# A change to a kernel

A Trainium2 kernel in Tile. Each change is traced through the code before it is run; then its result is given, and at the end why.

## The inputs

From the reference program:

~~~python
D_MODEL = 1024
BATCH = 1
SEQ = 2048
DEPTH = 1
D_PLE = 256
GRID_W = 64
D_NA = D_MODEL // 2
NA_HEADS = 8
NA_HEAD_DIM = D_NA // NA_HEADS
NA_WIN_H = 8
NA_WIN_W = 16
NA_QBLOCK_W = 16
NA_KBLOCK_W = 32
NA_BIAS_H = 2 * NA_WIN_H - 1
NA_BIAS_W = 2 * NA_WIN_W - 1
D_ML = D_MODEL - D_NA
ML_HEADS = 4
ML_HEAD_DIM = D_ML // ML_HEADS
ML_CONV = 5
ML_CHUNK = 128
N_GATES = 4 * ML_HEADS
D_IN = 3 * D_NA + 4 * D_ML + N_GATES
D_MIX = D_NA + D_ML
N_GROUPS = 4
EXPERTS_PER_GROUP = 8
N_EXPERTS = N_GROUPS * EXPERTS_PER_GROUP
TOP_K = 2
D_EXPERT = 512
MOE_BLOCK = 128
EPS = 1e-6
NEG_INF = -1e30
kernel_name = 'hybrid_na2d_mlstm_hmoe_encoder'
_drawn_inputs = setup_inputs
def setup_inputs(seed: int = 0) -> dict:
    key = jax.random.key(seed)
    ks = jax.random.split(key, 26)
    f32 = jnp.float32
    def nrm(k, shape, scale):
        return jax.random.normal(k, shape, f32) * scale
    def gain(k, shape):
        return 1.0 + nrm(k, shape, 0.02)
    f_bias = jnp.linspace(3.0, 6.0, ML_HEADS, dtype=f32)
    b_gate = jnp.concatenate([
        nrm(ks[2], (DEPTH, ML_HEADS), 0.1),
        f_bias + nrm(ks[3], (DEPTH, ML_HEADS), 0.1),
        nrm(ks[4], (DEPTH, ML_HEADS), 0.1),
        f_bias + nrm(ks[5], (DEPTH, ML_HEADS), 0.1)], axis=-1)
    return {
        'x': nrm(ks[0], (BATCH, SEQ, D_MODEL), 1.0),
        'p': nrm(ks[1], (DEPTH, BATCH, SEQ, D_PLE), 1.0),
        'w_in': nrm(ks[6], (DEPTH, D_MODEL, D_IN), D_MODEL ** -0.5),
        'b_gate': b_gate,
        'conv_w': nrm(ks[7], (DEPTH, ML_CONV, 2 * D_ML), ML_CONV ** -0.5),
        'conv_b': nrm(ks[8], (DEPTH, 2 * D_ML), 0.02),
        'rpb': nrm(ks[9], (DEPTH, NA_HEADS, NA_BIAS_H, NA_BIAS_W), 0.1),
        'g_na': gain(ks[10], (DEPTH, D_NA)),
        'g_ml': gain(ks[11], (DEPTH, D_ML)),
        'w_out': nrm(ks[12], (DEPTH, D_MIX, D_MODEL), D_MIX ** -0.5),
        'g_mix': gain(ks[13], (DEPTH, D_MODEL)),
        'g_moe': gain(ks[14], (DEPTH, D_MODEL)),
        'w_route_group': nrm(ks[15], (DEPTH, D_MODEL, N_GROUPS), D_MODEL ** -0.5),
        'b_route_group': nrm(ks[16], (DEPTH, N_GROUPS), 0.01),
        'w_route_expert': nrm(ks[17], (DEPTH, D_MODEL, N_EXPERTS), D_MODEL ** -0.5),
        'b_route_expert': nrm(ks[18], (DEPTH, N_EXPERTS), 0.01),
        'w_exp_gate': nrm(ks[19], (DEPTH, N_EXPERTS, D_MODEL, D_EXPERT), D_MODEL ** -0.5),
        'w_exp_up': nrm(ks[20], (DEPTH, N_EXPERTS, D_MODEL, D_EXPERT), D_MODEL ** -0.5),
        'w_exp_down': nrm(ks[21], (DEPTH, N_EXPERTS, D_EXPERT, D_MODEL), D_EXPERT ** -0.5),
        'g_ple': gain(ks[22], (DEPTH, D_MODEL)),
        'w_ple': nrm(ks[23], (DEPTH, D_PLE, D_MODEL), D_PLE ** -0.5),
        'w_ple_gate': nrm(ks[24], (DEPTH, D_MODEL, D_MODEL), D_MODEL ** -0.5),
        'g_final': gain(ks[25], (D_MODEL,)),
    }
def setup_inputs(seed=0):
    import zlib
    import numpy as np
    out = dict(_drawn_inputs(seed))
    spreads = {}
    factors = {'conv_b': 5.146,
     'g_na': 8.677,
     'g_ml': 16.028,
     'b_route_group': 29.642,
     'b_route_expert': 15.853,
     'g_ple': 64.0,
     'g_final': 7.855,
     'g_moe': 4.965}
    for name, (base, spread) in spreads.items():
        noise = np.random.default_rng([zlib.crc32(name.encode()), seed]).standard_normal(out[name].shape)
        drawn = base * np.exp(spread * noise) if base else spread * noise
        out[name] = jnp.asarray(drawn.astype(out[name].dtype))
    for name, factor in factors.items():
        out[name] = (out[name] * factor).astype(out[name].dtype)
    return out
~~~

## The kernel

This version passes the check below. Parts that the changes do not touch are left out, as marked.

~~~python
import math
from contextlib import ExitStack
import concourse.bass as bass
import concourse.tile as tile
from concourse import mybir
from concourse._compat import with_exitstack
F32 = mybir.dt.float32
R32 = mybir.dt.float32r
BF16 = mybir.dt.bfloat16
I32 = mybir.dt.int32
AF = mybir.ActivationFunctionType
OP = mybir.AluOpType
AX = mybir.AxisListType
PSUM = bass.MemoryType.PSUM
DRAM = bass.MemoryType.DRAM
S = 2048
D = 1024
EPS = 1e-6
NEG = -1e30
CONV = 5
def bcast_rows(ap, n, parts=128, off=0):
    return bass.AP(tensor=ap.tensor, offset=ap.offset + off, ap=[[0, parts], [1, n]])
@with_exitstack
def kernel_body(
    ctx: ExitStack, tc: tile.TileContext,
    x, p, w_in, b_gate, conv_w, conv_b, rpb, g_na, g_ml, w_out, g_mix, g_moe,
    w_route_group, b_route_group, w_route_expert, b_route_expert,
    w_exp_gate, w_exp_up, w_exp_down, g_ple, w_ple, w_ple_gate, g_final,
    na_hot, na_bad, out, stop=99,
):
# ... lines 31 to 33 left out
    w_in = w_in[0]
    dpool = ctx.enter_context(tc.tile_pool(name="scratch", bufs=1, space=DRAM))
    cpool = ctx.enter_context(tc.tile_pool(name="consts", bufs=1))
    q_s = dpool.tile([8, 128, S], F32, name="q_s")
    kh_s = dpool.tile([8, 64, S], F32, name="kh_s")
    kl_s = dpool.tile([8, 64, S], F32, name="kl_s")
    v_s = dpool.tile([S, 512], F32, name="v_s")
    qk_s = dpool.tile([1024, S], F32, name="qk_s")
    vm_s = dpool.tile([S, 512], F32, name="vm_s")
    so_s = dpool.tile([S, 512], F32, name="so_s")
# ... lines 44 to 47 left out
    y_s = dpool.tile([2 * S + NT * 128, D], F32, name="y_s")
    ji = cpool.tile([128, 128], I32, name="ji")
    nc.gpsimd.iota(ji, pattern=[[1, 128]], base=0, channel_multiplier=-1)
    ident = cpool.tile([128, 128], F32, name="ident")
    nc.vector.tensor_scalar(ident, ji, 0.0, None, op0=OP.is_equal)
# ... lines 53 to 56 left out
    def tok(c):
        return slice(c * 128, c * 128 + 128)
    def rsqrt(pool, ss, n, w):
# ... lines 60 to 67 left out
        for _ in range(3):
# ... lines 69 to 76 left out
    def rms_scale(pool, src, n, sq):
        ss = pool.tile([128, 1], F32, name="ss")
        nc.scalar.activation(sq, src, AF.Square, accum_out=ss)
        return rsqrt(pool, ss, n, 1)
    def split(hi, lo, src, sc=1.0):
        nc.scalar.activation(hi, src, AF.Copy, scale=sc)
        if sc == 1.0:
            nc.vector.tensor_tensor(lo, src, hi.bitcast(F32), op=OP.subtract)
        else:
            nc.vector.scalar_tensor_tensor(lo, src, sc, hi.bitcast(F32), op0=OP.mult, op1=OP.subtract)
    def sb(stack, name, bufs, side=None):
        return stack.enter_context(tc.tile_pool(name=name, bufs=bufs, side=side, reuse_waits="tile"))
    def psb(stack, name, bufs):
        return stack.enter_context(tc.tile_pool(name=name, bufs=bufs, space=PSUM, reuse_waits="tile"))
    RW = 1088
    rp_s = dpool.tile([8, 128, RW], F32, name="rp_s")
    yn_s = dpool.tile([S, 512], F32, name="yn_s")
    nm_s = dpool.tile([128, 128], F32, name="nm_s")
    wi_s = dpool.tile([128, 128], F32, name="wi_s")
    kn_s = dpool.tile([S, 512], F32, name="kn_s")
    cb_s = dpool.tile([16, 128, 516], F32, name="cb_s")
    h_s = dpool.tile([S, D], F32, name="h_s")
    t_s = dpool.tile([S, D], F32, name="t_s")
# ... lines 100 to 106 stand in the diff
    dcb = cpool.tile([128, 8, 16], F32, name="dcb")
    logit = cpool.tile([128, 16, 36], F32, name="logit")
    rev = cpool.tile([128, 128], F32, name="rev")
    ones = cpool.tile([128, 128], F32, name="ones")
    def gate_prep(gp, gps):
        j2 = gp.tile([128, 128], I32, name="j2", tag="g_b")
        nc.gpsimd.iota(j2, pattern=[[1, 128]], base=-127, channel_multiplier=1)
        nc.vector.tensor_scalar(rev, j2, 0.0, None, op0=OP.is_equal)
        nc.vector.memset(ones, 1.0)
        def T(nm, tag=None):
            return gp.tile([128, 128], F32, name=nm, tag=tag or nm)
        def P(shape):
            return gps.tile(shape, F32, name="gps", tag="mm")
        def local(src, nm):
            ps = P([128, 128])
            v = src.rearrange("p d h c -> p (d h c)")
            nc.tensor.matmul(ps[0:64], v[:, 0:64], ident, start=True, stop=True)
            nc.tensor.matmul(ps[64:128], v[:, 64:128], rev, start=True, stop=True)
            t = T(nm)
            nc.vector.tensor_copy(t, ps)
            return t
# ... lines 128 to 131 left out
        nc.scalar.activation(e, e, AF.Exp, scale=-1.0)
        z = T("g_z")
        nc.vector.tensor_scalar(z, e, 2.0, None, op0=OP.add)
        nc.vector.reciprocal(z, z)
# ... lines 136 to 151 left out
        pr = P([1, 2, 128])
        nc.tensor.matmul(pr[:, 0, :], cm, ident, start=True, stop=True)
        nc.tensor.matmul(pr[:, 1, :], b[:, 127:128], ident, start=True, stop=True)
        row = gp.tile([1, 2, 8, 16], F32, name="g_row")
        nc.vector.tensor_copy(row.rearrange("p a b c -> p a (b c)"), pr)
# ... lines 157 to 171 left out
        nc.scalar.activation(wi, nm, AF.Exp, bias=mc)
        ws = T("g_ws", "g_p")
        nc.scalar.activation(ws, u, AF.Exp, bias=nm[:, 127:128])
        gd = T("g_gd", "li")
        nc.vector.tensor_tensor(gd, b, M, op=OP.add)
        nc.scalar.activation(gd, gd, AF.Exp, scale=-1.0)
        dg = T("g_dg", "lf")
        nc.vector.tensor_scalar(dg, ident, wi[:, 127:128], None, op0=OP.mult)
        ps = P([128, 128])
        nc.tensor.matmul(ps, ones, dg, start=True, stop=True)
        nc.vector.tensor_copy(dcb.rearrange("p g c -> p (g c)"), ps)
        def turned(src):
            ps = P([128, 128])
            nc.tensor.transpose(ps, src, ident)
            t = gp.tile([128, 128], F32, name="g_t", bufs=2)
            nc.vector.tensor_copy(t, ps)
            return t
        for src, dst in ((u, u_c), (ws, ws_c), (gd, gd_c)):
            t = turned(src)
            ps = P([128, 64])
            nc.tensor.matmul(ps, rev, t[:, 64:128], start=True, stop=True)
            dv = dst.rearrange("p g c -> p (g c)")
            nc.vector.tensor_copy(dv[:, 0:64], t[:, 0:64])
            nc.vector.tensor_copy(dv[:, 64:128], ps)
        for src, dst in ((nm, nm_s), (wi, wi_s)):
            t = turned(src)
            ps = P([128, 128])
            nc.tensor.matmul(ps[64:128], t[:, 64:128], rev, start=True, stop=True)
            nc.vector.tensor_copy(src[64:128], ps[64:128])
            nc.sync.dma_start(dst, src)
    def na_phase(wk, psc):
        v_r = v_s.rearrange("(r c) d -> r c d", c=64)
# ... lines 204 to 284 stand in the diff
                                        axis=AX.X, op=OP.add)
            r = rsqrt(wk, ss.rearrange("p a b -> p (a b)"), 64, 16)
            rv = r.rearrange("p (a o) -> p a o", o=1).to_broadcast([128, 16, 64])
            ov = o_all.rearrange("p a (b d) -> p (a b) d", d=64)
            nc.vector.tensor_tensor(ov, ov, rv, op=OP.mult)
            g_ = gna[:, hg * 256:hg * 256 + 256].rearrange("p (o d) -> p o d", o=1).to_broadcast([128, 4, 256])
            nc.gpsimd.tensor_tensor(o_all, o_all, g_, op=OP.mult)
# ... lines 292 to 302 stand in the diff
        cw = epool.tile([128, CONV, 8], F32, name="cw", bufs=1)
        cb_ = epool.tile([128, 8], F32, name="cb_", bufs=1)
# ... lines 305 to 315 stand in the diff
        aT = {}
        def norm_block(xpool, ptp, b):
            hi = apool.tile([128, 8, 512], R32, name="a_hi", tag="a_hi")
            lo = apool.tile([128, 8, 512], R32, name="a_lo", tag="a_lo")
            aT[b] = (hi, lo)
            for t in range(4):
                r0 = b * 512 + t * 128
                xt = xpool.tile([128, D], F32, name="xt")
                nc.sync.dma_start(xt, x[r0:r0 + 128, :])
                xn = xpool.tile([128, D], F32, name="xn")
                r = rms_scale(xpool, xt, D, xn)
                nc.vector.scalar_tensor_tensor(xn, xt, r, gm, op0=OP.mult, op1=OP.mult)
                for k0 in (0, 4):
                    tp = ptp.tile([128, 4, 128], F32, name="tp")
                    for k in range(4):
                        nc.tensor.transpose(tp[:, k, :], xn[:, (k0 + k) * 128:(k0 + k + 1) * 128], ident)
                    split(hi[:, k0:k0 + 4, t * 128:(t + 1) * 128], lo[:, k0:k0 + 4, t * 128:(t + 1) * 128], tp)
        def col_group(W, ct, b):
            hi, lo = aT[b]
# ... lines 335 to 344 stand in the diff
            hi, lo = aT[b]
            ps = pmm.tile([128, 512], F32, name="mm")
# ... lines 347 to 355 stand in the diff
            for ct in range(2):
                h0 = u * 4 + ct * 2
                ps = col_group(W, ct, b)
                eh = pool.tile([128, 512], R32, name="eh")
                el = pool.tile([128, 512], R32, name="el")
                if is_k:
                    split(eh, el, ps)
                else:
                    perm = "p (c i j) -> p i c j"
                    split(eh.rearrange(perm, c=4, i=8), el.rearrange(perm, c=4, i=8),
                          ps.rearrange("p (i c j) -> p i c j", c=4, i=8))
                tk = slice(b * 512, b * 512 + 512)
                for j in range(2):
                    pr = slice(j * 64, j * 64 + 64)
                    dh, dl = (kh_s[h0 + j], kl_s[h0 + j]) if is_k else (q_s[h0 + j, 0:64], q_s[h0 + j, 64:128])
                    nc.scalar.dma_start(dh[:, tk], eh.bitcast(F32)[pr])
                    nc.gpsimd.dma_start(dl[:, tk], el.bitcast(F32)[pr])
        def do_v(W, u, b):
            for t in range(4):
                ps = row_group(W, 256, b, t)
                ev = epool.tile([128, 512], F32, name="ev")
                nc.scalar.activation(ev[:, :256], ps[:, :256], AF.Copy)
                r0 = b * 512 + t * 128
                nc.scalar.dma_start(v_s[r0:r0 + 128, u * 256:u * 256 + 256], ev[:, :256])
        def do_vog(W, u, b):
            c0 = u * 260
            for t in range(4):
                ps = row_group(W, 260, b, t)
                ev = epool.tile([128, 512], F32, name="ev")
                tt = b * 4 + t
                nv = max(0, min(512 - c0, 260))
                no = max(0, min(1024 - c0, 260)) - nv
                if nv:
                    nc.scalar.activation(ev[:, :nv], ps[:, :nv], AF.Copy)
                    nc.scalar.dma_start(vm_s[tok(tt), c0:c0 + nv], ev[:, :nv])
                if no:
                    oc = c0 + nv - 512
# ... lines 393 to 401 left out
        def do_mqk(W, u, b):
            for ct in range(2):
                c = u * 2 + ct
                z = epool.tile([128, 520], F32, name="z")
                o0 = 2 if b == 0 else 4
                if b == 0:
                    nc.vector.memset(z[:, 0:2], 0.0)
                else:
                    nc.vector.tensor_copy(z[:, 0:4], tail[:, c, :])
                if b == 3:
                    nc.vector.memset(z[:, 516:518], 0.0)
                ps = col_group(W, ct, b)
                nc.scalar.activation(z[:, o0:o0 + 512], ps, AF.Copy)
                if b < 3:
                    nc.vector.tensor_copy(tail[:, c, :], z[:, o0 + 508:o0 + 512])
                n = (510, 512, 512, 514)[b]
                t0 = 0 if b == 0 else b * 512 - 2
                acc = epool.tile([128, 520], F32, name="acc")
                nc.scalar.activation(acc[:, :n], z[:, 0:n], AF.Identity, bias=cb_[:, c:c + 1], scale=cw[:, 0, c:c + 1])
                for j in range(1, CONV):
                    nc.vector.scalar_tensor_tensor(acc[:, :n], z[:, j:j + n], cw[:, j, c:c + 1], acc[:, :n],
                                                   op0=OP.mult, op1=OP.add)
                nc.scalar.activation(z[:, :n], acc[:, :n], AF.Sigmoid)
                sc = 128.0 ** -0.5 if c < 4 else 1.0
                nc.vector.scalar_tensor_tensor(acc[:, :n], acc[:, :n], sc, z[:, :n], op0=OP.mult, op1=OP.mult)
                nc.gpsimd.dma_start(qk_s[c * 128:c * 128 + 128, t0:t0 + n], acc[:, :n])
        with ExitStack() as p0:
            xpool = sb(p0, "a_x", 2)
            ptp = psb(p0, "a_tp", 2)
            gm = xpool.tile([128, D], F32, name="gm", bufs=1)
            nc.sync.dma_start(gm, bcast_rows(g_mix, D))
            def unit(kind, u):
                if kind == "q":
                    return load_w(u * 256, 256, 0.125), lambda W, b: do_qk(W, u, b, xpool, False)
                if kind == "k":
                    return load_w(512 + u * 256, 256), lambda W, b: do_qk(W, u, b, xpool, True)
                if kind == "v":
                    return load_w(1024 + u * 256, 256), lambda W, b: do_v(W, u, b)
                if kind == "g":
                    return load_w(2560 + u * 260, 260), lambda W, b: do_vog(W, u, b)
                return load_w(1536 + u * 256, 256), lambda W, b: do_mqk(W, u, b)
            def run(units, blocks):
                us = [unit(*u) for u in units]
                for b in blocks:
                    for W, f in us:
                        f(W, b)
            norm_block(xpool, ptp, 0)
            Wq = unit("q", 0)
            norm_block(xpool, ptp, 1)
            nc.sync.dma_start(gml, bcast_rows(g_ml, 512))
            for j in range(CONV):
                nc.sync.dma_start(cw[:, j, :], conv_w[0, j].rearrange("(c p) -> p c", p=128))
            nc.sync.dma_start(cb_, conv_b[0].rearrange("(c p) -> p c", p=128))
            rt = xpool.tile([8, 26, 32], F32, name="xt")
            nc.vector.memset(rt, 0.0)
            nc.sync.dma_start(rt[:, 5:20, 0:31], rpb[0])
            for i in range(8):
                nc.sync.dma_start(bass.AP(tensor=rp_s.tensor, offset=rp_s.offset + i * (16 * RW + 32),
                                          ap=[[128 * RW, 8], [RW + 1, 16], [1, 832]]),
                                  rt.rearrange("h (o a) b -> h o (a b)", o=1).to_broadcast([8, 16, 832]))
            for b in (0, 1):
                Wq[1](Wq[0], b)
            for u in (("q", 1), ("k", 0), ("k", 1), ("v", 0), ("v", 1), ("g", 0), ("g", 1), ("g", 2), ("g", 3),
                      ("m", 0), ("m", 1)):
                run([u], (0, 1))
            run([("m", 2), ("m", 3)], (0, 1))
            norm_block(xpool, ptp, 2)
            norm_block(xpool, ptp, 3)
            run([("q", 0), ("q", 1)], (2, 3))
            for u in (("k", 0), ("k", 1), ("v", 0), ("v", 1)):
# ... lines 472 to 487 stand in the diff
    for k in range(8):
        raw = wopool.tile([128, D], F32, name="wo_raw", bufs=1)
        nc.sync.dma_start(raw, w_out[0, k * 128:(k + 1) * 128, :])
        hi = wopool.tile([128, D], R32, name="wo_hi", bufs=8)
        lo = wopool.tile([128, D], R32, name="wo_lo", bufs=8)
        split(hi, lo, raw)
        his.append(hi)
        los.append(lo)
    if stop <= 2:
        return
    with ExitStack() as ph:
        lc = sb(ph, "l_c", 1)
        lw = sb(ph, "l_w", 2)
        pqk = psb(ph, "l_qk", 1)
        pnd = psb(ph, "l_nd", 2)
        pst = psb(ph, "l_st", 1)
        pmm = psb(ph, "l_mm", 3)
        ptp = psb(ph, "l_tp", 1)
        mk = []
        for d, op in ((0, OP.is_lt), (1, OP.is_gt)):
            m = lc.tile([128, 1, 128], F32, name=f"mk{d}")
            nc.vector.tensor_scalar(m[:, 0, :], ji, 0.0, NEG, op0=op, op1=OP.mult)
            mk.append(m.to_broadcast([128, 4, 128]))
# ... lines 511 to 521 left out
        def new_state(d, cc, C, kn, v1):
            vw = lw.tile([128, 4, 129], F32, name="vw")
            wv = ws_c[:, d * 4:d * 4 + 4, cc:cc + 1]
            nc.gpsimd.tensor_tensor(vw, v1, wv.to_broadcast([128, 4, 129]), op=OP.mult)
# ... lines 526 to 541 left out
        for c in range(15, -1, -1):
# ... lines 543 to 546 left out
            for h in range(4):
                nc.tensor.transpose(ps[:, h, :], kT[:, h, :], ident)
            kn = lw.tile([128, 4, 128], F32, name="kn")
            nc.scalar.activation(kn, ps, AF.Copy)
# ... lines 551 to 554 left out
        def attend(c, C):
# ... lines 556 to 568 left out
            for d in range(2):
                cc = c if d == 0 else 15 - c
                bc = lw.tile([128, 4, 128], F32, name="bc")
                nc.sync.dma_start(bc, bass.AP(tensor=nm_s.tensor, offset=nm_s.offset + (d * 64 + cc) * 128,
                                              ap=[[0, 128], [2048, 4], [1, 128]]))
                qw = lw.tile([128, 4, 128], F32, name="qw")
                nc.sync.dma_start(qw, bass.AP(tensor=wi_s.tensor, offset=wi_s.offset + (d * 64 + cc) * 128,
# ... lines 576 to 579 left out
                for h in range(4):
                    nc.scalar.activation(E[:, h, :], bc[:, h, :], AF.Exp, bias=u_c[:, d * 4 + h, cc:cc + 1])
# ... lines 582 to 585 left out
                for hp_ in range(2):
# ... lines 587 to 591 left out
                    nds.append(nd)
# ... lines 593 to 596 left out
                    nc.vector.reciprocal(dv, dv)
                    for j in range(2):
                        h = hp_ * 2 + j
                        src = nd[:, j, 0:128]
                        if d == 0:
                            nc.scalar.activation(hf[:, h, :], src, AF.Copy, scale=dn[:, h:h + 1])
# ... lines 603 to 608 left out
        def mixed(c, hf):
# ... lines 610 to 614 left out
            sq = lw.tile([128, 128], F32, name="sq_m", bufs=1)
            for h in range(4):
                nc.scalar.activation(sq, hf[:, h, :], AF.Square, accum_out=ss[:, h:h + 1])
# ... lines 618 to 621 left out
            yh = lw.tile([128, 8, 128], R32, name="yh")
            yl = lw.tile([128, 8, 128], R32, name="yl")
            for k0 in (0, 4):
                ty = pmm.tile([128, 4, 128], F32, name="mm")
                for j in range(4):
                    src = yn[:, j * 128:j * 128 + 128] if k0 == 0 else hf[:, j, :]
                    nc.tensor.transpose(ty[:, j, :], src, ident)
                split(yh[:, k0:k0 + 4, :], yl[:, k0:k0 + 4, :], ty)
            return yh, yl
        def project(c, yh, yl):
            hx = lw.tile([128, D], F32, name="hx")
            nc.sync.dma_start(hx, x[tok(c), :])
            for c2 in range(2):
                ps = pmm.tile([128, 512], F32, name="mm")
                cs = slice(c2 * 512, c2 * 512 + 512)
                m = 0
                for k in range(8):
                    for a_, w_ in ((yh, his[k]), (yh, los[k]), (yl, his[k])):
                        nc.tensor.matmul(ps, a_[:, k, :], w_[:, cs], start=(m == 0), stop=(m == 23))
                        m += 1
                nc.vector.tensor_tensor(hx[:, cs], ps, hx[:, cs], op=OP.add)
# ... lines 643 to 648 left out
        def route(c, tn):
            tT = lw.tile([128, 8, 128], F32, name="tT", bufs=1)
            for k0 in (0, 4):
                tp = ptp.tile([128, 4, 128], F32, name="tp")
                for k in range(4):
                    nc.tensor.transpose(tp[:, k, :], tn[:, (k0 + k) * 128:(k0 + k + 1) * 128], ident)
                nc.scalar.activation(tT[:, k0:k0 + 4, :], tp, AF.Copy)
            lg = pmm.tile([128, 36], F32, name="mm")
# ... lines 657 to 680 left out
    with ExitStack() as ph:
        pp = sb(ph, "p_w", 2, "right")
        pps = psb(ph, "p_ps", 2)
        rp = sb(ph, "r_w", 1, "right")
        rps = psb(ph, "r_ps", 1)
        def rt3(nm, n=32):
            return rp.tile([128, 16, n], F32, name=nm)
        def b3(ap, n):
            return ap.rearrange("p (c o) -> p c o", o=1).to_broadcast([128, 16, n])
        def be(ap, n=32):
            return ap.rearrange("p (o e) -> p o e", o=1).to_broadcast([128, 16, n])
# ... lines 692 to 701 left out
        nc.gpsimd.iota(dump, pattern=[[128, NT]], base=2 * S + 1, channel_multiplier=1,
# ... lines 703 to 725 left out
        nc.scalar.activation(gl, gl, AF.Exp)
        gs = red("gs", gl, OP.add)
        nc.vector.tensor_scalar(og, og, 1.0, 1e30, op0=OP.subtract, op1=OP.mult)
        for g in range(4):
            ev = el[:, :, g * 8:g * 8 + 8]
            tt(ev, ev, og[:, :, g:g + 1].to_broadcast([128, 16, 8]), OP.add)
        m1, oh1 = first_max("f1", el, 32)
        el2 = rt3("el2")
        nc.vector.scalar_tensor_tensor(el2, oh1, NEG, el, op0=OP.mult, op1=OP.add)
# ... lines 735 to 738 left out
        nc.scalar.activation(el2, el2, AF.Exp)
        zs = red("zs", el2, OP.add)
        tt(m2, m2, m1, OP.subtract)
        nc.scalar.activation(m2, m2, AF.Exp)
        nc.vector.reciprocal(zs, zs)
        tt(m2, m2, zs, OP.mult)
        tt(m1, m2, zs, OP.add)
        nc.vector.reciprocal(m1, m1)
        nc.vector.reciprocal(gs, gs)
# ... lines 748 to 767 left out
        ka = key.rearrange("p (e o) -> p e o", o=1).to_broadcast([128, 32, 32])
        kb = key.rearrange("p (o e) -> p o e", o=1).to_broadcast([128, 32, 32])
# ... lines 770 to 797 left out
        sl = rt3("sl")
        tt(sl, pos, be(cap), OP.is_lt)
        tt(sl, sl, be(ab), OP.mult)
        tt(sl, sl, be(bb), OP.add)
        tt(sl, sl, pos, OP.add)
# ... lines 803 to 822 left out
        for kk, o_ in enumerate((oh1, oh2)):
            tt(o_, o_, sl, OP.mult)
# ... lines 825 to 843 left out
        nc.vector.tensor_scalar(idx, idx, S - 1, None, op0=OP.bitwise_and)
# ... lines 845 to 849 left out
        wph = pp.tile([128, 2, D], R32, name="wph", bufs=1)
        wpl = pp.tile([128, 2, D], R32, name="wpl", bufs=1)
        split(wph, wpl, wpr)
        for c in range(16):
            pt = pp.tile([128, 256], F32, name="pt_p")
            nc.sync.dma_start(pt, p[0, 0, tok(c), :])
            tp = pps.tile([128, 2, 128], F32, name="ptp")
            for k in range(2):
                nc.tensor.transpose(tp[:, k, :], pt[:, k * 128:k * 128 + 128], ident)
            th = pp.tile([128, 2, 128], R32, name="pth")
            tl = pp.tile([128, 2, 128], R32, name="ptl")
            split(th, tl, tp)
            po = pp.tile([128, D], F32, name="po_p")
            for c2 in range(2):
                ps = pps.tile([128, 512], F32, name="pmm")
                cs = slice(c2 * 512, c2 * 512 + 512)
                m = 0
                for k in range(2):
                    for a_, w_ in ((th, wph), (th, wpl), (tl, wph)):
                        nc.tensor.matmul(ps, a_[:, k, :], w_[:, k, cs], start=(m == 0), stop=(m == 5))
                        m += 1
                nc.scalar.activation(po[:, cs], ps, AF.Copy)
            nc.scalar.dma_start(ple_s[tok(c), :], po)
    if stop <= 4:
        return
    with ExitStack() as ph:
        NPC = 14
        wp = ph.enter_context(tc.tile_pool(name="m_w", reuse_waits="tile", bufs=NPC))
        pgu = ph.enter_context(tc.tile_pool(name="m_gu", reuse_waits="tile", bufs=4, space=PSUM))
        ptr = ph.enter_context(tc.tile_pool(name="m_tr", reuse_waits="tile", bufs=2, space=PSUM))
        py = ph.enter_context(tc.tile_pool(name="m_y", reuse_waits="tile", bufs=2, space=PSUM))
        def piece(src):
            raw = wp.tile([128, D], F32, name="m_raw", tag="m_raw", bufs=4)
            nc.sync.dma_start(raw.rearrange("p (k c) -> p k c", k=src.shape[1]), src)
            hi = wp.tile([128, D], R32, name="m_hi", tag="m_hi")
            lo = wp.tile([128, D], R32, name="m_lo", tag="m_lo")
            split(hi, lo, raw)
            return hi, lo
        def expert(ev):
            out_ = []
            for w_, rows in ((w_exp_gate, 256), (w_exp_up, 256), (w_exp_down, 128)):
                out_.append([piece(w_[0, bass.ds(ev, 1), k * rows:(k + 1) * rows, :]
                                   .rearrange("o (k p) f -> p (o k) f", p=128)) for k in range(4)])
            return out_
        def transposed(pool, src, n, nm, bufs):
            hi = pool.tile([128, n, 128], R32, name=nm + "h", bufs=bufs)
            lo = pool.tile([128, n, 128], R32, name=nm + "l", bufs=bufs)
            for k0 in range(0, n, 4):
                tp = ptr.tile([128, 4, 128], F32, name="tr")
                for k in range(4):
                    nc.tensor.transpose(tp[:, k, :], src[:, (k0 + k) * 128:(k0 + k + 1) * 128], ident)
                split(hi[:, k0:k0 + 4, :], lo[:, k0:k0 + 4, :], tp)
            return hi, lo
        def prod(pairs, pieces, w, c0):
            per = D // w
            n = per * len(pieces)
            for q, (wh, wl) in enumerate(pieces):
                for ps, hi, lo in pairs:
                    for kk in range(per):
                        k = q * per + kk
                        o = kk * w + c0
                        for i, (a_, w_) in enumerate(((hi, wh), (hi, wl), (lo, wh))):
                            nc.tensor.matmul(ps, a_[:, k, :], w_[:, o:o + 512], start=(k == 0 and i == 0),
                                             stop=(k == n - 1 and i == 2))
        with tc.tile_pool(name="m_x", reuse_waits="tile", bufs=2) as mp:
            scat = []
            def blocks(weights, ixs_, dsts, again=False):
                xs = []
                for ix in ixs_:
                    xg = mp.tile([128, D], F32, name="xg", bufs=3)
                    nc.gpsimd.indirect_dma_start(out=xg, out_offset=None, in_=t_s,
                                                 in_offset=bass.IndirectOffsetOnAxis(ap=ix, axis=0))
                    xs.append(transposed(mp, xg, 8, "x", 4))
# ... lines 923 to 925 left out
                for ps, _, _ in gps_:
                    hs = mp.tile([128, 512], F32, name="hs", bufs=3)
                    nc.scalar.activation(hs, ps, AF.Silu)
                    hss.append(hs)
                ups_ = [(pgu.tile([128, 512], F32, name="gu"), xh, xl) for xh, xl in xs]
                prod(ups_, weights[1], 512, 0)
                for hs, (ps, _, _), ds_ in zip(hss, ups_, dsts):
# ... lines 933 to 935 left out
                    for c2 in range(2):
                        ps_y = py.tile([128, 512], F32, name="py")
                        prod([(ps_y, hh, hl)], weights[2], 1024, c2 * 512)
                        nc.scalar.activation(yo[:, c2 * 512:c2 * 512 + 512], ps_y, AF.Copy)
                    st = nc.gpsimd.indirect_dma_start(
                        out=y_s, out_offset=bass.IndirectOffsetOnAxis(ap=ds_, axis=0), in_=yo, in_offset=None)
                    if not again:
                        for o_ in scat:
                            tc.declare_no_dep(st.ins, o_.ins, reason="every slot has a row of its own")
                        scat.append(st)
            nov = nc.values_load(novr[0:1, 0:1], min_val=0, max_val=NOV)
            with tc.For_i(0, nov) as j:
                oe = mp.tile([1, 1], I32, name="oe")
                nc.vector.tensor_copy(oe, oid[0:1, bass.ds(j, 1)])
                ov_ = nc.sync.value_load(oe[0:1, 0:1], min_val=0, max_val=31)
                ox = mp.tile([128, 1], I32, name="ox")
                nc.vector.tensor_copy(ox, idx[:, bass.ds(j + NB, 1)])
                od = mp.tile([128, 1], I32, name="od")
                nc.vector.tensor_copy(od, dst[:, bass.ds(j + NB, 1)])
# ... lines 955 to 957 left out
            for r in range(N2):
                order.append(r)
# ... lines 960 to 962 left out
            for r in order:
                ev = nc.sync.value_load(eid[0:1, r:r + 1], min_val=0, max_val=31)
                b0 = r + min(r, N2) + min(r, N3)
                bks = [b0 + j for j in range(1 + (r < N2) + (r < N3))]
# ... lines 967 to 969 left out
        ep = ph.enter_context(tc.tile_pool(name="e_x", reuse_waits="tile", bufs=2))
# ... lines 971 to 975 left out
        def ple_in(c):
# ... lines 977 to 980 left out
            for r0, w_ in ((0, w1), (S, w2)):
                yg = ep.tile([128, D], F32, name="yg")
                nc.sync.dma_start(yg, y_s[r0 + c * 128:r0 + c * 128 + 128, :])
                nc.vector.scalar_tensor_tensor(h, yg, w_[:, c:c + 1], h, op0=OP.mult, op1=OP.add)
# ... lines 985 to 988 left out
        def ple_out(c, h, pl, nh, nl):
            n_ = ep.tile([128, D], F32, name="n3")
            for c2 in range(2):
                ps = pgu.tile([128, 512], F32, name="gu")
                prod([(ps, nh, nl)], wg, 1024, c2 * 512)
                cs = slice(c2 * 512, c2 * 512 + 512)
                nc.scalar.activation(n_[:, cs], ps, AF.Sigmoid)
            nc.vector.tensor_tensor(n_, n_, pl, op=OP.mult)
            nc.vector.tensor_tensor(h, h, n_, op=OP.add)
            r = rms_scale(ep, h, D, n_)
            nc.vector.scalar_tensor_tensor(n_, h, r, gfi, op0=OP.mult, op1=OP.mult)
            nc.gpsimd.dma_start(out[tok(c), :], n_)
        st = {}
        for c in range(17):
            if c < 16:
                st[c] = ple_in(c)
            if c >= 1:
                ple_out(c - 1, *st.pop(c - 1))
_INS = ['x', 'p', 'w_in', 'b_gate', 'conv_w', 'conv_b', 'rpb', 'g_na', 'g_ml', 'w_out', 'g_mix', 'g_moe',
        'w_route_group', 'b_route_group', 'w_route_expert', 'b_route_expert',
# ... lines 1009 to 1030 stand in the diff
    arrays['na_hot'], arrays['na_bad'] = _na_consts()
    return arrays
def kernel(**inputs):
    import concourse.bacc as bacc
    from concourse.bass_utils import run_bass_kernel_spmd
    nc = bacc.Bacc("TRN2", target_bir_lowering=False, num_devices=1)
    arrays, args = {}, []
    for name, a in host_arrays(inputs).items():
        arrays[f"in_{name}_dram"] = a
        args.append(nc.dram_tensor(f"in_{name}_dram", a.shape, mybir.dt.from_np(a.dtype), kind="ExternalInput").ap())
    args.append(nc.dram_tensor("out_0_dram", (1, S, D), F32, kind="ExternalOutput").ap())
    with tile.TileContext(nc, schedule_with_timeline_sim=True) as tc:
        kernel_body(tc, *args)
    r = run_bass_kernel_spmd(nc, [arrays], core_ids=[0])
    return r.results[0]["out_0_dram"]
~~~

## The check

Each version is built for the chip and then run in the instruction-level simulator with its race detector on. The run must end, and the outputs must be finite and agree with the reference within bounds. A version can fail by a data race, a semaphore race, a deadlock, NaN or inf, wrong values, a read of memory that it has not written, or a refusal by the build. The simulator fills memory that was never written with NaN and refuses most reads of bytes that still belong to an earlier tile. Tile gives a tile its slot at its first write; tiles of one tag take their slots in the order in which the code first writes them, while other ready work may be reordered; a deadlock over slots is found when the kernel is built.

## Change 1, to the kernel above

~~~diff
--- before.py
+++ after.py
@@ -100,7 +100,7 @@
     ple_s = dpool.tile([S, D], F32, name="ple_s")
     KC0 = (0, 8, 24, 32)
     CT = (0, 1, 1, 2)
-    RB = ((0, 0, 12, 0, 0), (8, 4, 16, 1, -4), (16, 12, 16, 1, -4), (24, 20, 12, 2, -4))
+    RB = ((0, 0, 12, 0), (8, 4, 16, -4), (16, 12, 16, -4), (24, 20, 12, -4))
     u_c = cpool.tile([128, 8, 16], F32, name="u_c")
     ws_c = cpool.tile([128, 8, 16], F32, name="ws_c")
     gd_c = cpool.tile([128, 8, 16], F32, name="gd_c")
@@ -204,81 +204,84 @@
         qhs, kls = [], []
         for i in range(2):
             qhs.append(wk.tile([128, 512], R32, name=f"qh{i}", bufs=1))
-            kls.append(wk.tile([128, 1024], R32, name=f"kl{i}", bufs=1))
-            nc.gpsimd.dma_start(qhs[i][64:120, :], na_hot)
+            kls.append(wk.tile([128, 1280], R32, name=f"kl{i}", bufs=1))
+            nc.gpsimd.dma_start(qhs[i][64:128, :], na_hot[i])
         gna = wk.tile([128, 512], F32, name="gna", bufs=1)
         nc.sync.dma_start(gna, bcast_rows(g_na, 512))
-        def row_block(rb):
-            r0, k0, nr, rtype, dk = RB[rb]
+        def unit(rb, hg, h, K0, kd, kl, bt, vL, o_all):
+            r0, k0, nr, dk = RB[rb]
             n = nr * 32
             nch = n // 128
-            if rb != 2:
-                for i in range(2):
-                    nc.gpsimd.dma_start(kls[i][64:120, :], na_bad[rtype])
-            for h in range(8):
-                if h % 4 == 0:
-                    o_all = wk.tile([128, 4, 256], F32, name="o_all")
-                    vL = []
+            qt = wk.tile([128, 512], R32, name="qt")
+            nc.gpsimd.dma_start(qt, q_s[h, :, r0 * 64:r0 * 64 + 512])
+            qh = qhs[rb % 2]
+            nc.gpsimd.dma_start(qh[0:64, :], q_s[h, 0:64, r0 * 64:r0 * 64 + 512])
+            po = psc.tile([128, 4, 64], F32, name="po", bufs=1)
+            mn = wk.tile([128, 4], F32, name="mn")
+            sm = wk.tile([128, 4], F32, name="sm")
+            kv = kd.rearrange("p (i c) -> p i c", c=64)
+            lv = kl.rearrange("p (i c) -> p i c", c=64)
+            rl = k0 - K0
+            for cb in range(4):
+                sc = psc.tile([128, 512], F32, name="sc")
+                qc = slice(cb * 128, cb * 128 + 128)
+                kc = slice(KC0[cb], KC0[cb] + 32)
+                nc.tensor.matmul(sc[:, :n], qt[:, qc], kv[:, rl:rl + nr, kc], start=True, stop=False)
+                nc.tensor.matmul(sc[:, :n], qh[:, qc], lv[:, rl:rl + nr, kc], start=False, stop=True)
+                pt = wk.tile([128, 512], F32, name="pt", tag="pt", bufs=3)
+                b0 = (dk + 4) * 32 + 16 - 8 * CT[cb]
+                nc.vector.tensor_tensor_reduce(pt[:, :n], sc[:, :n], bt[:, b0:b0 + n], -1.0, 3e38,
+                                               op0=OP.add, op1=OP.min, accum_out=mn[:, cb:cb + 1])
+                nc.scalar.activation(pt[:, :n], pt[:, :n], AF.Exp, bias=mn[:, cb:cb + 1], scale=-1.0,
+                                     accum_out=sm[:, cb:cb + 1])
+                tp = psc.tile([128, 4, 128], F32, name="tp")
+                for c in range(nch):
+                    nc.tensor.transpose(tp[:, c, :], pt[:, c * 128:(c + 1) * 128], ident)
+                pT = wk.tile([128, 4, 128], F32, name="pT")
+                if cb % 2:
+                    nc.vector.tensor_copy(pT[:, :nch, :], tp[:, :nch, :])
+                else:
+                    nc.scalar.activation(pT[:, :nch, :], tp[:, :nch, :], AF.Copy)
+                for c in range(nch):
+                    nc.tensor.matmul(po[:, cb, :], pT[:, c, :], vL[rl // 4 + c][cb][:, (h % 4) * 64:(h % 4) * 64 + 64],
+                                     start=(c == 0), stop=(c == nch - 1))
+            rs = wk.tile([128, 4, 1], F32, name="rs")
+            nc.vector.reciprocal(rs[:, :, 0], sm)
+            hc = (h % 4) * 64
+            nc.vector.tensor_tensor(o_all[:, :, hc:hc + 64], po, rs.to_broadcast([128, 4, 64]), op=OP.mult)
+            if h % 4 == 3:
+                finish(o_all, r0, hg)
+        def row_blocks(pr):
+            K0 = 12 * pr
+            for i in range(2):
+                nc.gpsimd.dma_start(kls[i][64:128, :], na_bad[pr])
+            for hg in range(2):
+                vL = []
+                for rg in range(5):
+                    r_ = K0 + 4 * rg
+                    vL.append([])
                     for cb in range(4):
-                        t = wk.tile([128, 4, 256], F32, name="vL", tag="vL", bufs=4)
-                        for rg in range(nch):
-                            r_ = k0 + 4 * rg
-                            nc.sync.dma_start(t[:, rg, :],
-                                              v_r[r_:r_ + 4, KC0[cb]:KC0[cb] + 32, h * 64:h * 64 + 256])
-                        vL.append(t)
-                qt = wk.tile([128, 512], R32, name="qt")
-                nc.gpsimd.dma_start(qt, q_s[h, :, r0 * 64:r0 * 64 + 512])
-                kd = wk.tile([128, 1024], R32, name="kd")
-                qh, kl = qhs[h % 2], kls[h % 2]
-                nc.gpsimd.dma_start(qh[0:64, :], q_s[h, 0:64, r0 * 64:r0 * 64 + 512])
-                ksl = slice(k0 * 64, (k0 + nr) * 64)
-                kh = kh_s[h, :, ksl]
-                nc.gpsimd.dma_start(kd[:, :nr * 64], bass.AP(tensor=kh.tensor, offset=kh.offset,
-                                                             ap=[[0, 2], [S, 64], [1, nr * 64]]))
-                nc.gpsimd.dma_start(kl[0:64, :nr * 64], kl_s[h, :, ksl])
-                bias = wk.tile([128, 3, 512], F32, name="bt")
-                off = h * 128 * RW + (dk + 12) * 32 - 1
-                nc.sync.dma_start(bias[:, :, :n], bass.AP(tensor=rp_s.tensor, offset=rp_s.offset + off,
-                                                          ap=[[RW, 128], [8, 3], [1, n]]))
-                po = psc.tile([128, 4, 64], F32, name="po", bufs=1)
-                mn = wk.tile([128, 4], F32, name="mn")
-                sm = wk.tile([128, 4], F32, name="sm")
-                kv = kd.rearrange("p (i c) -> p i c", c=64)
-                lv = kl.rearrange("p (i c) -> p i c", c=64)
-                for cb in range(4):
-                    sc = psc.tile([128, 512], F32, name="sc")
-                    q_ = qt[:, cb * 128:cb * 128 + 128]
-                    kc = slice(KC0[cb], KC0[cb] + 32)
-                    nc.tensor.matmul(sc[:, :n], q_, kv[:, :nr, kc], start=True, stop=False)
-                    nc.tensor.matmul(sc[:, :n], qh[0:120, cb * 128:cb * 128 + 128], lv[0:120, :nr, kc],
-                                     start=False, stop=True)
-                    s_ = wk.tile([128, 512], F32, name="s_", tag="s_", bufs=3)
-                    nc.vector.tensor_tensor_reduce(s_[:, :n], sc[:, :n], bias[:, 2 - CT[cb], :n], -1.0, 3e38,
-                                                   op0=OP.add, op1=OP.min, accum_out=mn[:, cb:cb + 1])
-                    pt = s_
-                    nc.scalar.activation(pt[:, :n], s_[:, :n], AF.Exp, bias=mn[:, cb:cb + 1], scale=-1.0,
-                                         accum_out=sm[:, cb:cb + 1])
-                    tp = psc.tile([128, 4, 128], F32, name="tp")
-                    for c in range(nch):
-                        nc.tensor.transpose(tp[:, c, :], pt[:, c * 128:(c + 1) * 128], ident)
-                    pT = wk.tile([128, 4, 128], F32, name="pT")
-                    if cb % 2:
-                        nc.vector.tensor_copy(pT[:, :nch, :], tp[:, :nch, :])
-                    else:
-                        nc.scalar.activation(pT[:, :nch, :], tp[:, :nch, :], AF.Copy)
-                    for c in range(nch):
-                        nc.tensor.matmul(po[:, cb, :], pT[:, c, :], vL[cb][:, c, (h % 4) * 64:(h % 4) * 64 + 64],
-                                         start=(c == 0), stop=(c == nch - 1))
-                rs = wk.tile([128, 4, 1], F32, name="rs")
-                nc.vector.reciprocal(rs[:, :, 0], sm)
-                hc = (h % 4) * 64
-                nc.vector.tensor_tensor(o_all[:, :, hc:hc + 64], po, rs.to_broadcast([128, 4, 64]), op=OP.mult)
-                if h % 4 == 3:
-                    finish(o_all, r0, h // 4)
+                        t = wk.tile([128, 256], F32, name="vL", tag="vL", bufs=22)
+                        nc.sync.dma_start(t, v_r[r_:r_ + 4, KC0[cb]:KC0[cb] + 32, hg * 256:hg * 256 + 256])
+                        vL[-1].append(t)
+                os_ = [wk.tile([128, 4, 256], F32, name="o_all", bufs=3) for _ in range(2)]
+                for h in range(hg * 4, hg * 4 + 4):
+                    kd = wk.tile([128, 1280], R32, name="kd")
+                    kl = kls[h % 2]
+                    ksl = slice(K0 * 64, K0 * 64 + 1280)
+                    kh = kh_s[h, :, ksl]
+                    nc.gpsimd.dma_start(kd, bass.AP(tensor=kh.tensor, offset=kh.offset,
+                                                    ap=[[0, 2], [S, 64], [1, 1280]]))
+                    nc.gpsimd.dma_start(kl[0:64, :], kl_s[h, :, ksl])
+                    bt = wk.tile([128, 528], F32, name="bt")
+                    nc.sync.dma_start(bt, bass.AP(tensor=rp_s.tensor, offset=rp_s.offset + h * 128 * RW + 255,
+                                                  ap=[[RW, 128], [1, 528]]))
+                    for j in range(2):
+                        unit(pr * 2 + j, hg, h, K0, kd, kl, bt, vL, os_[j])
         def finish(o_all, r0, hg):
             ss = wk.tile([128, 4, 4], F32, name="ss_o")
             for cp in range(2):
-                sq = wk.tile([128, 8, 64], F32, name="sq_o", tag="s_", bufs=3)
+                sq = wk.tile([128, 8, 64], F32, name="sq_o", tag="pt", bufs=3)
                 nc.scalar.activation(sq.rearrange("p a b -> p (a b)"),
                                      o_all[:, cp * 2:cp * 2 + 2, :].rearrange("p a b -> p (a b)"), AF.Square)
                 nc.vector.tensor_reduce(ss[:, cp * 2:cp * 2 + 2, :].rearrange("p a b -> p (a b)"), sq,
@@ -292,11 +295,11 @@
             for cb in range(4):
                 nc.gpsimd.dma_start(yv[r0:r0 + 8, cb * 16:cb * 16 + 16, hg * 256:hg * 256 + 256], o_all[:, cb, :])
         yv = yn_s.rearrange("(r c) d -> r c d", c=64)
-        return row_block
+        return row_blocks
     wo = ExitStack()
     with ExitStack() as ph:
         apool = sb(ph, "a_act", 2)
-        wpool = sb(ph, "a_w", 4)
+        wpool = sb(ph, "a_w", 6)
         epool = sb(ph, "a_ev", 2)
         pmm = psb(ph, "a_mm", 3)
         gml = epool.tile([128, 512], F32, name="gml", bufs=1)
@@ -305,11 +308,11 @@
         tail = epool.tile([128, 8, 4], F32, name="tail", bufs=1)
         def load_w(c0, w, sc=1.0):
             pieces = []
-            for k0 in (0, 4):
-                raw = wpool.tile([128, 4, w], F32, name="w_raw", tag="w_raw", bufs=2)
-                nc.sync.dma_start(raw, w_in[k0 * 128:(k0 + 4) * 128, c0:c0 + w].rearrange("(k p) c -> p k c", p=128))
-                hi = wpool.tile([128, 4, w], R32, name="w_hi", tag="w_hi")
-                lo = wpool.tile([128, 4, w], R32, name="w_lo", tag="w_lo")
+            for k0 in range(0, 8, 2):
+                raw = wpool.tile([128, 2, w], F32, name="w_raw", tag="w_raw", bufs=3)
+                nc.sync.dma_start(raw, w_in[k0 * 128:(k0 + 2) * 128, c0:c0 + w].rearrange("(k p) c -> p k c", p=128))
+                hi = wpool.tile([128, 2, w], R32, name="w_hi", tag="w_hi")
+                lo = wpool.tile([128, 2, w], R32, name="w_lo", tag="w_lo")
                 split(hi, lo, raw, sc)
                 pieces.append((hi, lo))
             return pieces
@@ -335,10 +338,10 @@
             ps = pmm.tile([128, 512], F32, name="mm")
             n = 0
             for k in range(8):
-                wh, wl = W[k // 4]
+                wh, wl = W[k // 2]
                 sl = slice(ct * 128, ct * 128 + 128)
                 for w_, a_ in ((wh, hi), (wh, lo), (wl, hi)):
-                    nc.tensor.matmul(ps, w_[:, k % 4, sl], a_[:, k, :], start=(n == 0), stop=(n == 23))
+                    nc.tensor.matmul(ps, w_[:, k % 2, sl], a_[:, k, :], start=(n == 0), stop=(n == 23))
                     n += 1
             return ps
         def row_group(W, w, b, t):
@@ -347,9 +350,9 @@
             n = 0
             sl = slice(t * 128, t * 128 + 128)
             for k in range(8):
-                wh, wl = W[k // 4]
+                wh, wl = W[k // 2]
                 for w_, a_ in ((wh, hi), (wl, hi), (wh, lo)):
-                    nc.tensor.matmul(ps[:, :w], a_[:, k, sl], w_[:, k % 4, :w], start=(n == 0), stop=(n == 23))
+                    nc.tensor.matmul(ps[:, :w], a_[:, k, sl], w_[:, k % 2, :w], start=(n == 0), stop=(n == 23))
                     n += 1
             return ps
         def do_qk(W, u, b, pool, is_k):
@@ -472,16 +475,14 @@
                 run([u], (2, 3))
         gw = sb(ph, "g_w", 1)
         na = ExitStack()
-        row_block = na_phase(sb(na, "n_w", 2, "right"), psb(na, "n_sc", 2))
-        for rb in range(2):
-            row_block(rb)
+        row_blocks = na_phase(sb(na, "n_w", 2, "right"), psb(na, "n_sc", 2))
+        row_blocks(0)
         for u in range(4):
             run([("g", u)], (2, 3))
         gate_prep(gw, pmm)
         for u in range(4):
             run([("m", u)], (2, 3))
-        for rb in range(2, 4):
-            row_block(rb)
+        row_blocks(1)
         na.close()
     wopool = sb(wo, "wo", 2, "right")
     his, los = [], []
@@ -1009,22 +1010,23 @@
         'w_exp_gate', 'w_exp_up', 'w_exp_down', 'g_ple', 'w_ple', 'w_ple_gate', 'g_final']
 def _na_consts():
     import numpy as np
-    hot = np.zeros((56, 4, 8, 16), np.float32)
-    bad = np.zeros((3, 56, 16, 64), np.float32)
+    hot = np.zeros((2, 64, 4, 8, 16), np.float32)
+    bad = np.zeros((2, 64, 20, 64), np.float32)
+    for j in range(2):
+        for i in range(8):
+            hot[j, 8 * j + i, :, i, :] = 1
     for cb, (g, kc0) in enumerate(((0, 0), (1, 8), (2, 24), (0, 32))):
-        for i in range(8):
-            hot[i, cb, i, :] = 1
         kc = kc0 + np.arange(32)
         for j in range(16):
-            hot[8 + 16 * g + j, cb, :, j] = 1
+            hot[:, 16 + 16 * g + j, cb, :, j] = 1
             cs = np.clip(16 * cb + j - 8, 0, 48)
-            bad[:, 8 + 16 * g + j, :, kc0:kc0 + 32] = np.where((kc >= cs) & (kc < cs + 16), 0, NEG)
-    for a, (r0, k0, nr) in enumerate(((0, 0, 12), (8, 4, 16), (24, 20, 12))):
-        kr = k0 + np.arange(nr)
-        for i in range(8):
-            rs = np.clip(r0 + i - 4, 0, 24)
-            bad[a, i, :nr, :] = np.where((kr >= rs) & (kr < rs + 8), 0, NEG)[:, None]
-    return hot.reshape(56, 512), bad.reshape(3, 56, 1024)
+            bad[:, 16 + 16 * g + j, :, kc0:kc0 + 32] = np.where((kc >= cs) & (kc < cs + 16), 0, NEG)
+    for a in range(2):
+        kr = 12 * a + np.arange(20)
+        for i in range(16):
+            rs = np.clip(16 * a + i - 4, 0, 24)
+            bad[a, i] = np.where((kr >= rs) & (kr < rs + 8), 0, NEG)[:, None]
+    return hot.reshape(2, 64, 512), bad.reshape(2, 64, 1280)
 def host_arrays(inputs):
     import numpy as np
     arrays = {n: np.ascontiguousarray(inputs[n]) for n in _INS}
~~~

### Trace

1. The hunks in order.
 - `RB` loses its type field.
 - `na_phase`: `kls` grow to `[128, 1280]`, and the hot rows fill partitions 64:128. `unit` and `row_blocks` replace `row_block`. `vL` has 22 buffers of `[128, 256]`, `o_all` has 3, `kd` is 1280 wide, `bt` is 528 wide, and tag `s_` becomes `pt`.
 - `finish` uses tag `pt`.
 - Pool `a_w` goes from 4 to 6 buffers.
 - `load_w` makes four pieces of two k-tiles, with `w_raw` at 3 buffers.
 - `col_group` and `row_group` index `W[k // 2]` and `k % 2`.
 - The calls become `row_blocks(0)` and `row_blocks(1)`.
 - `_na_consts` returns `(2, 64, 512)` and `(2, 64, 1280)`.

2. Row ranges. `K0 = 12 * pr` gives 0 and 12, and `rl = k0 - K0` gives 0, 4, 0, 8 for the four row blocks. With `nr` of 12, 16, 16, 12, `rl + nr` ends at 12, 20, 16, 20, inside the 20 loaded rows. For `pr = 1`, `ksl` is 768 to 2048, the end of `S`. In range.

3. Mask constants. Does `qhs[rb % 2]` meet the right hot rows? `rb = pr * 2 + j`, so `rb % 2 = j`. Hot row `8*j + i` selects `bad[a, 8j + i]`, built for image row `16a + 8j + i`, which is `r0 + i`. Column rows are 16 to 63, so 64 partitions are filled exactly. Groups with g = 0 (`cb` 0 and 3) use disjoint columns 0:32 and 32:64. The mask holds, and all 128 partitions of `qh` and `kl` are written before the second matmul: 64:128 by the constants, 0:64 by the per-unit and per-head DMAs.

4. Bias. The old element was `(dk+12)*32 - 1 + 8*(2-CT)` = 32dk + 399 - 8CT. The new one is 255 + `(dk+4)*32 + 16 - 8*CT`, the same value. The largest ends are 144 + 384 = 528 and 16 + 512 = 528, equal to the tile width. In `rp_s`, row 127 is written from column 239 to 1071, and the read is 255 to 783. Covered.

5. V tiles. `vL[rl // 4 + c]` reaches 1 + 3 = 4 for block 1 and 2 + 2 = 4 for block 3, the last of five. Twenty tiles are live in 22 slots. The next head group's third tile waits for the first group's units, which need nothing later. `o_all` has two live in 3 slots, and its second next-group tile waits on `finish`, already earlier in order. No cycle there.

6. Tag `pt`. The tiles are 512 floats in both uses, and `sq_o` is `[128, 8, 64]`, also 512. PSUM stays 2 `sc` + 2 `tp` + 1 `po` beside 3 `mm`: eight banks. Bytes per partition: the weights go from 33280 + 8320 to 24960 + 6240, which is -10400. The attention pool changes by +2048 (`kd`), +2048 (`kls`), +6144 (`vL`), -8064 (`bt`) and +4096 (`o_all`), which is +6272. The sum falls, so space is no concern.

7. Weight indices. `k // 2` runs 0 to 3 over four pieces and `k % 2` over two planes. Piece q holds rows `q*256` to `q*256 + 255`, so k = 5 reads piece 2, plane 1. Correct.

8. Weight slots. How many `w_hi` tiles are live together? One unit now holds four. `Wq` and every single-unit `run` fit in 6. But `run([("m", 2), ("m", 3)], (0, 1))` executes `us = [unit(*u) for u in units]`, loading both units, and then loops blocks outside units. Usage order is m2 b0, m3 b0, m2 b1, m3 b1. Both units need all their pieces throughout: eight tiles in six slots. Formerly it was two pieces each, four tiles in four slots.

9. Can reordering free a slot? Slots 1 to 4 hold m2's pieces and slots 5 and 6 hold m3's pieces 0 and 1. m3's piece 2 is tile seven, and waits for m2's piece 0. That piece is released only after its last readers, m2's b1 matmuls for `ct` 0 and 1. Those readers write tag `mm`, three buffers, first-written in code order. m3's two b0 tiles (`ct` 0 and 1) come before m2's two b1 tiles.
 - m3 b0 `ct` 0 and `ct` 1 can each start with k = 0 to 3, then stop at k = 4, which reads `W[2]`. They hold two of the three `mm` banks.
 - m2 b1 `ct` 0 may take the third bank and finish its 24 matmuls.
 - m2 b1 `ct` 1 needs a bank. The two stalled m3 tiles cannot release theirs. The third is released only after `nc.scalar.activation(z[:, o0:o0 + 512], ps, AF.Copy)` reads it.

10. Does that evacuation get a `z`? `epool` has 2 buffers. The tiles of m3 b0, `ct` 0 and 1, come earlier in the code, so they take both `z` slots with their `memset`, and they are released only after their own matmuls finish. m2 b1 `ct` 0 therefore has no `z`, its bank stays held, and m2 b1 `ct` 1 never starts. So m2's piece 0 is never released, m3's piece 2 never gets a slot, and m3 b0 never finishes. The cycle closes for any order that keeps first writes of a tag in code order.

11. The same shape recurs at `run([("q", 0), ("q", 1)], (2, 3))`, again eight tiles on six slots, but the m pair comes first. The remaining places are single units: `run([u], ...)`, `run([("g", u)], (2, 3))` and `run([("m", u)], (2, 3))`, each with four of six.

12. Weighing. The attention rewrite traces clean in ranges, masks, bias and tags. The weight tiles do not: two units interleaved over blocks keep eight `w_hi` (and eight `w_lo`) tiles alive on six slots, with the releasing readers behind the starved ones. This does not depend on timing, and it should show up while the kernel is being built, before any value is computed. The forecast is a slot deadlock.

Verdict before the run: it deadlocks (chance of passing: 4 in 100).

### Result

The version deadlocked.

~~~text
DeadlockException: Deadlock detected!
Tile w_hi_2976 (needed by I-2978, InstActivation from kernel.py::82) is waiting for a slot of tag 'w_hi' (without tag= or offset=, a tile's tag is its name) of pool 'a_w' (bufs=6); all of that tag's slots are held by w_hi_2940, w_hi_2946, w_hi_2952, w_hi_2958, w_hi_2964, w_hi_2970.
Tile w_raw_3564 (needed by I-3565, InstDMACopy from kernel.py::313) is waiting for a slot of tag 'w_raw' (without tag= or offset=, a tile's tag is its name) of pool 'a_w' (bufs=3); all of that tag's slots are held by w_raw_2974, w_raw_2980, w_raw_3558.
Tile z_3138 (needed by I-3139, InstTensorCopy from kernel.py::413) is waiting for a slot of tag 'z' (without tag= or offset=, a tile's tag is its name) of pool 'a_ev' (bufs=2); all of that tag's slots are held by z_3062, z_3100.
Tile mm_3178 (needed by I-3179, InstMatmult from kernel.py::344) is waiting for a slot of tag 'mm' (without tag= or offset=, a tile's tag is its name) of pool 'a_mm' (bufs=3); all of that tag's slots are held by mm_3064, mm_3102, mm_3140.
Tile a_hi_3290 (needed by I-3316, InstActivation from kernel.py::82) is waiting for a slot of tag 'a_hi' (without tag= or offset=, a tile's tag is its name) of pool 'a_act' (bufs=2); all of that tag's slots are held by a_hi_116, a_hi_274.
Tile tp_3344 (needed by I-3345, InstMatmult from kernel.py::334) is waiting for a slot of tag 'tp' (without tag= or offset=, a tile's tag is its name) of pool 'a_tp' (bufs=2); all of that tag's slots are held by tp_3311, tp_3318.
Tile xn_3393 (needed by I-3395, InstActivation from kernel.py::79) is waiting for a slot of tag 'xn' (without tag= or offset=, a tile's tag is its name) of pool 'a_x' (bufs=2); all of that tag's slots are held by xn_3327, xn_3360.
Tile xt_3459 (needed by I-3460, InstDMACopy from kernel.py::327) is waiting for a slot of tag 'xt' (without tag= or offset=, a tile's tag is its name) of pool 'a_x' (bufs=2); all of that tag's slots are held by xt_3391, xt_3426.
[cut]
~~~

## Trying a fix

Steps 8 to 10 found it: `w_hi_2976` waits on six held slots, with `z_3138` and `mm_3178` closing the cycle. Step 11 names the q pair. A repair must keep one unit's four pieces live; running units singly does so without the bytes of `bufs=8`.

~~~diff
--- before.py
+++ after.py
@@ -468,8 +468,10 @@
                       ("m", 0), ("m", 1)):
                 run([u], (0, 1))
-            run([("m", 2), ("m", 3)], (0, 1))
+            run([("m", 2)], (0, 1))
+            run([("m", 3)], (0, 1))
             norm_block(xpool, ptp, 2)
             norm_block(xpool, ptp, 3)
-            run([("q", 0), ("q", 1)], (2, 3))
+            run([("q", 0)], (2, 3))
+            run([("q", 1)], (2, 3))
             for u in (("k", 0), ("k", 1), ("v", 0), ("v", 1)):
                 run([u], (2, 3))
~~~

Each unit now needs four of six weight slots, and the next unit's third piece waits only for matmuls that come earlier in code order, so `mm` and `z` cannot close the cycle. Space and values are unchanged: `tail` is kept per channel group and still runs block 0 before block 1. The risk left is a fault in the attention rewrite that the deadlock hid. Chance of passing: 88 in 100.

The patched version passed the check.

The pass confirms that units run singly fit six slots, and that neither the space nor the attention rewrite hid a second fault; the patched version was not run on a chip. The patch cures the fault and keeps the change. It gives up the interleaving in which both m units, and both q units, finish one block before the next. The q hunk was not tested alone, so its need is not proven.

## Why change 1 failed

The deciding rule, slots at first write and in code order per tag, is Tile's; the counts come from the code. A piece's slot returns only after its last reader, and here that reader is written after the one that is starved. Before the change each unit had two pieces, so a pair of units kept four tiles in four slots, and no load waited for a reader written later.

On a chip. The build stops while the instructions are being ordered, so no program exists and nothing reaches a chip.

The trace in hindsight. The forecast was right. Step 8 decided it: eight tiles in six slots. Steps 9 and 10 followed it through `mm` and `z`, and the message names the same stall. The byte sums, bias offsets and row ranges recount. The q pair in step 11 has the same shape; the build stopped before it mattered, so that failure was not run, and the patched version runs that pair as single units. The pass of the patched version, which leaves attention alone, also supports steps 2 to 5.

To carry over. When a load is cut into more tiles per unit, multiply the new count by the units that a loop keeps alive together and compare it with the tag's slots. If it is larger, check whether the readers that would free a slot are written after the reader that is starved.
